# A change to a kernel

A Trainium2 kernel in raw Bass. Each change is traced through the code before it is run; then its result is given, and at the end why.

## The inputs

From the reference program:

~~~python
D_MODEL = 1024
BATCH = 1
SEQ = 2048
DEPTH = 1
CHUNK = 64
HEAD_DIM = 64
SB_WIDTH = D_MODEL // 2
N_SB_HEADS = SB_WIDTH // HEAD_DIM
POOL_WINDOWS = (2, 4, 8, 16)
N_POOL_GROUPS = len(POOL_WINDOWS)
POOL_WIDTH = D_MODEL // 2
POOL_GROUP_DIM = POOL_WIDTH // N_POOL_GROUPS
N_BRANCHES = 2
MIX_PROJ_WIDTH = 3 * SB_WIDTH + POOL_WIDTH + N_BRANCHES * D_MODEL
Q_BLOCK = 128
N_EXPERT_GROUPS = 4
EXPERTS_PER_GROUP = 8
N_EXPERTS = N_EXPERT_GROUPS * EXPERTS_PER_GROUP
TOP_K_INNER = 2
D_EXPERT = D_MODEL // 2
MOE_BLOCK = 256
N_MOD = 6
EPS = 1e-6
kernel_name = 'hybrid_stickbreak_pool_hmoe_block'
_drawn_inputs = setup_inputs
def setup_inputs(seed: int = 0) -> dict:
    key = jax.random.key(seed)
    ks = jax.random.split(key, 20)
    f32 = jnp.float32
    def nrm(k, shape, scale):
        return jax.random.normal(k, shape, f32) * scale
    L = DEPTH
    return {
        'x': nrm(ks[0], (BATCH, SEQ, D_MODEL), 1.0),
        'c': nrm(ks[1], (BATCH, D_MODEL), 1.0),
        'norm1_g': 1.0 + nrm(ks[2], (L, D_MODEL), 0.05),
        'norm2_g': 1.0 + nrm(ks[3], (L, D_MODEL), 0.05),
        'w_ada': nrm(ks[4], (L, D_MODEL, N_MOD * D_MODEL), 0.5 * D_MODEL ** -0.5),
        'b_ada': nrm(ks[5], (L, N_MOD * D_MODEL), 0.01),
        'w_in': nrm(ks[6], (L, D_MODEL, MIX_PROJ_WIDTH), D_MODEL ** -0.5),
        'pool_w': nrm(ks[7], (L, N_POOL_GROUPS, POOL_GROUP_DIM, POOL_GROUP_DIM), POOL_GROUP_DIM ** -0.5),
        'pool_scale': 1.0 + nrm(ks[8], (L, POOL_WIDTH), 0.1),
        'w_branch_sb': nrm(ks[9], (L, SB_WIDTH, D_MODEL), SB_WIDTH ** -0.5),
        'w_branch_pool': nrm(ks[10], (L, POOL_WIDTH, D_MODEL), POOL_WIDTH ** -0.5),
        'w_out': nrm(ks[11], (L, D_MODEL, D_MODEL), D_MODEL ** -0.5),
        'w_route_group': nrm(ks[12], (L, D_MODEL, N_EXPERT_GROUPS), D_MODEL ** -0.5),
        'b_route_group': nrm(ks[13], (L, N_EXPERT_GROUPS), 0.01),
        'w_route_expert': nrm(ks[14], (L, N_EXPERT_GROUPS, D_MODEL, EXPERTS_PER_GROUP), D_MODEL ** -0.5),
        'b_route_expert': nrm(ks[15], (L, N_EXPERT_GROUPS, EXPERTS_PER_GROUP), 0.01),
        'w_exp_gate': nrm(ks[16], (L, N_EXPERTS, D_MODEL, D_EXPERT), D_MODEL ** -0.5),
        'w_exp_up': nrm(ks[17], (L, N_EXPERTS, D_MODEL, D_EXPERT), D_MODEL ** -0.5),
        'w_exp_down': nrm(ks[18], (L, N_EXPERTS, D_EXPERT, D_MODEL), D_EXPERT ** -0.5),
        'norm_f_g': 1.0 + nrm(ks[19], (D_MODEL,), 0.05),
    }
def setup_inputs(seed=0):
    import zlib
    import numpy as np
    out = dict(_drawn_inputs(seed))
    spreads = {}
    factors = {'norm1_g': 4.256,
     'norm2_g': 3.151,
     'b_ada': 4.518,
     'pool_scale': 3.355,
     'b_route_group': 8.0,
     'b_route_expert': 8.0}
    for name, (base, spread) in spreads.items():
        noise = np.random.default_rng([zlib.crc32(name.encode()), seed]).standard_normal(out[name].shape)
        drawn = base * np.exp(spread * noise) if base else spread * noise
        out[name] = __import__('jax').numpy.asarray(drawn.astype(out[name].dtype))
    for name, factor in factors.items():
        out[name] = (out[name] * factor).astype(out[name].dtype)
    return out
~~~

## The kernel

This version passes the check below. Parts that the changes do not touch are left out, as marked.

~~~python
from contextlib import ExitStack
import concourse.bass as bass
from concourse import mybir
ALU = mybir.AluOpType
ACT = mybir.ActivationFunctionType
AX_X = mybir.AxisListType.X
F32 = mybir.dt.float32
I32 = mybir.dt.int32
U32 = mybir.dt.uint32
F32R = mybir.dt.float32r
ds = bass.ds
P = 128
SEQ, D = 2048, 1024
KD = D // P
TILES = SEQ // P
BANK = 512
HD = 64
SBW = D // 2
PAIRS = SBW // P
POOLW = D // 2
# ... lines 21 to 29 left out
K_OFF, V_OFF, P_OFF, GS_OFF, GP_OFF = SBW, 2 * SBW, 3 * SBW, 3 * SBW + POOLW, 3 * SBW + POOLW + D
# ... lines 31 to 79 left out
def modulation_phase(nc, ins, mod1, mod2, gate2):
    SLOTS_W, N = 3, 6 * D // BANK
    with ExitStack() as stack:
# ... lines 83 to 89 left out
        w_loaded = s.sems("w_loaded", SLOTS_W)
# ... lines 91 to 96 left out
        def _(sp):
# ... lines 98 to 101 left out
            with sp.Fori(0, N // SLOTS_W) as i:
                for u in range(SLOTS_W):
                    sp.wait_ge(product_done, i * SLOTS_W + u + 1)
                    sp.dma_start(w[:, u], w_ada[:, :, ds(i * (SLOTS_W * BANK) + u * BANK, BANK)]).then_inc(w_loaded[u], 16)
# ... lines 106 to 112 left out
        def _(pe):
            pe.sem_inc(product_done, SLOTS_W)
            pe.wait_ge(wide_done, KD)
            with pe.Fori(0, N // SLOTS_W) as i:
                for u in range(SLOTS_W):
                    pe.wait_ge(w_loaded[u], i * 16 + 16)
# ... lines 119 to 123 left out
        def _(dve):
# ... lines 125 to 134 left out
                dve.wait_ge(product_done, SLOTS_W + n + 1)
                out_row, at = (mod1, 0) if n * BANK < 2 * D else (mod2, 2 * D) if n * BANK < 5 * D else (gate2, 5 * D)
                part = out_row[:, n * BANK - at:(n + 1) * BANK - at]
                dve.tensor_tensor(part, part, out[:, n % SLOTS_W], ALU.add).then_inc(added, 1)
            dve.wait_ge(added, SLOTS_W + N)
            dve.wait_ge(g_loaded, 32)
            for j, scale in enumerate((mod1[:, D:2 * D], mod2[:, 2 * D:3 * D])):
                dve.scalar_tensor_tensor(scale, scale, 1.0, g[:, j], ALU.add, ALU.mult).then_inc(act_done, 1)
            dve.wait_ge(act_done, 3)
def norm1_phase(nc, ins, const, mod1, hT):
    with ExitStack() as stack:
        s = Scope(nc, stack, "n1")
        x, h = s.sb("x", [P, 2, D]), s.sb("h", [P, 2, D])
        junk = s.sb("junk", [P, D])
        ssq, rms, rstd = s.sb("ssq", [P, 2]), s.sb("rms", [P, 2]), s.sb("rstd", [P, 2])
        turned = s.ps("turned", [P, 2, KD * P])
        x_loaded = s.sems("x_loaded", 2)
        ssq_done, rms_done, rstd_done = s.sem("ssq_done"), s.sem("rms_done"), s.sem("rstd_done")
        scaled, turn_done, hT_done = s.sem("scaled"), s.sem("turn_done"), s.sem("hT_done")
        h_done = s.sem("h_done")
        shift, scale = mod1[:, 0:D], mod1[:, D:2 * D]
        block = stack.enter_context(nc.Block())
        @block.sync
        def _(sp):
            with sp.Fori(0, TILES // 2) as i:
                for u in range(2):
                    sp.wait_ge(scaled, 2 * i + u + 1)
                    sp.dma_start(x[:, u], ins["x"][0, ds(i * (2 * P) + u * P, P), :]).then_inc(x_loaded[u], 16)
        @block.scalar
        def _(act):
            def square(i, u):
                act.wait_ge(x_loaded[u], i * 16 + 16)
                act.activation(junk[:], x[:, u], ACT.Square, accum_out=ssq[:, u:u + 1]).then_inc(ssq_done, 1)
                act.wait_ge(ssq_done, 2 * i + u + 1)
                act.activation(rms[:, u:u + 1], ssq[:, u:u + 1], ACT.Sqrt, bias=const["eps"][:],
                               scale=1.0 / D).then_inc(rms_done, 1)
            def evacuate(i, u):
                act.wait_ge(turn_done, 2 * i + (u + 3))
                act.copy(hT[:, :, ds(i * (2 * P) + u * P, P)], turned[:, u].rearrange("p (k t) -> p k t", k=KD)).then_inc(hT_done, 1)
            act.sem_inc(hT_done, 2)
            square(0, 0)
            with act.Fori(0, TILES // 2 - 1) as i:
                square(i, 1)
                evacuate(i, 0)
                square(i + 1, 0)
                evacuate(i, 1)
            square(TILES // 2 - 1, 1)
            evacuate(TILES // 2 - 1, 0)
            evacuate(TILES // 2 - 1, 1)
            act.wait_ge(hT_done, 2 + TILES)
        @block.vector
        def _(dve):
            dve.sem_inc(scaled, 2)
            with dve.Fori(0, TILES // 2) as i:
                for u in range(2):
                    dve.wait_ge(rms_done, 2 * i + u + 1)
                    dve.reciprocal(rstd[:, u:u + 1], rms[:, u:u + 1]).then_inc(rstd_done, 1)
                    dve.wait_ge(rstd_done, 2 * i + u + 1)
                    dve.wait_ge(turn_done, 2 * i + u + 1)
                    dve.scalar_tensor_tensor(h[:, u], x[:, u], rstd[:, u:u + 1], scale, ALU.mult, ALU.mult).then_inc(scaled, 1)
                    dve.wait_ge(scaled, 2 * i + (u + 3))
                    dve.tensor_tensor(h[:, u], h[:, u], shift, ALU.add).then_inc(h_done, 1)
        @block.tensor
        def _(pe):
            pe.sem_inc(turn_done, 2)
            with pe.Fori(0, TILES // 2) as i:
                for u in range(2):
                    pe.wait_ge(h_done, 2 * i + u + 1)
                    pe.wait_ge(hT_done, 2 * i + u + 1)
                    for k in range(KD):
                        mm = pe.transpose(turned[:, u, k * P:(k + 1) * P], h[:, u, k * P:(k + 1) * P], const["ident"][:])
                    mm.then_inc(turn_done, 1)
def attention_phase(nc, ins, const, hT, o_dram):
    CHUNK = BANK // P
    CHUNKS = SEQ // BANK
    RING = 3
    steps = []
    for q in range(TILES):
        for k in range(q, TILES, CHUNK):
            steps.append((q, k, min(CHUNK, TILES - k), k == q, k + CHUNK >= TILES))
# ... lines 215 to 221 stand in the diff
        raw = s.sb("raw", [P, KD, P])
        w = [s.sb(f"w_{part}", [P, 3, KD, P], F32R) for part in PARTS]
        piece = [s.sb(f"piece_{part}", [P, RING, BANK], F32R) for part in PARTS]
        q_sides = [s.sb(f"q_sides{h}", [P, SEQ], F32R) for h in range(2)]
        k_twice = [s.sb(f"k_twice{h}", [P, SEQ], F32R) for h in range(2)]
        k_low = s.sb("k_low", [P, SEQ], F32R)
        vT = s.sb("vT", [P, SEQ + 1])
        dv = s.sb("dv", [P, TILES, P])
        stay = s.sb("stay", [P, 2, 2, BANK])
        prod = s.sb("prod", [P, 2, 2, BANK])
        dvT = prod[:, 0]
        prodT = [[s.sb(f"prodT{u}{h}", [P, BANK]) for h in range(2)] for u in range(2)]
        o = s.sb("o", [P, 2, P])
        z = s.ps("z", [P, 4, BANK])
        turned = s.ps("turned", [P, 2, BANK])
        acc = s.ps("acc", [P, 2, BANK])
        banks = ((z[:, 0], z[:, 1], z[:, 2]), (z[:, 3], turned[:, 0], turned[:, 1]))
        w_loaded, w_high, w_low, v_pad = s.sem("w_loaded"), s.sem("w_high"), s.sem("w_low"), s.sem("v_pad")
        piece_high, piece_low, piece_used = s.sem("piece_high"), s.sem("piece_low"), s.sem("piece_used")
        high_done, low_done = s.sem("high_done"), s.sem("low_done")
        dvT_done, dv_turned, dv_done = s.sem("dvT_done"), s.sem("dv_turned"), s.sem("dv_done")
        z_done, stay_done, prod_done = s.sem("z_done"), s.sem("stay_done"), s.sem("prod_done")
        turn_done, prodT_done, pv_done = s.sem("turn_done"), s.sem("prodT_done"), s.sem("pv_done")
        o_done, o_stored = s.sem("o_done"), s.sems("o_stored", 2)
        w_in = ins["w_in"][0].rearrange("(k p) n -> p k n", p=P)
        block = stack.enter_context(nc.Block())
        def at(g, n, h):
            return g * (2 * N) + (2 * n + h + 1)
        def side(h, other=False):
            a = HD * (1 - h if other else h)
            return slice(a, a + HD)
        @block.tensor
        def _(pe):
            pe.sem_inc(piece_used, RING)
            pe.wait_ge(v_pad, 1)
            with pe.Fori(0, PAIRS) as g:
                pe.wait_ge(w_low, g * 3 + 3)
                def turn_dv(c):
                    pe.wait_ge(dvT_done, g * CHUNKS + (c + 1))
                    if c >= 2:
                        pe.wait_ge(dv_done, g * CHUNKS + (c - 1))
                    for t in range(CHUNK):
                        mm = pe.transpose(acc[:, c % 2, t * P:(t + 1) * P], dvT[:, c % 2, t * P:(t + 1) * P], const["ident"][:])
                    mm.then_inc(dv_turned, 1)
                for c in range(CHUNKS):
                    if c >= 2:
                        pe.wait_ge(high_done, g * (7 * CHUNKS) + 7 * (c - 1))
                        pe.wait_ge(low_done, g * (4 * CHUNKS) + 4 * (c - 1))
                    for k in range(KD):
                        n = c * KD + k
                        pe.wait_ge(piece_low, g * PIECES + (n + 1))
                        for j in range(3):
                            for a, b in ((0, 0), (0, 1), (1, 0)):
                                mm = pe.matmul(banks[c % 2][j], w[a][:, j, k], piece[b][:, n % RING],
                                               start=(k == 0 and a + b == 0), stop=(k == KD - 1 and a == 1))
                        mm.then_inc(piece_used, 1)
                    if c >= 2:
                        if c == 2:
                            pe.wait_ge(o_done, g * TILES + 1)
                        turn_dv(c - 2)
                pe.wait_ge(high_done, g * (7 * CHUNKS) + 7 * (CHUNKS - 1))
                pe.wait_ge(low_done, g * (4 * CHUNKS) + 4 * (CHUNKS - 1))
                def scores(n):
                    q, k, m, _, _ = steps[n]
                    for h in range(2):
                        if n >= 2:
                            pe.wait_ge(stay_done, at(g, n - 2, h))
                        out, queries, keys = z[:, 2 * (n % 2) + h, 0:m * P], slice(q * P, (q + 1) * P), slice(k * P, (k + m) * P)
                        pe.matmul(out, q_sides[h][:, queries], k_twice[h][:, keys], start=True, stop=False)
                        pe.matmul(out, q_sides[h][side(h), queries], k_low[side(h), keys], start=False, stop=True).then_inc(z_done, 1)
                def turn(n):
                    m = steps[n][2]
                    for h in range(2):
                        pe.wait_ge(prod_done, at(g, n, h))
                        if n >= 1:
                            pe.wait_ge(prodT_done, at(g, n - 1, h))
                        for b in range(m):
                            mm = pe.transpose(turned[:, h, b * P:(b + 1) * P], prod[:, h, n % 2, b * P:(b + 1) * P],
                                              const["ident"][:])
                        mm.then_inc(turn_done, 1)
                def weigh(n):
                    q, k, m, first, last = steps[n]
                    for h in range(2):
                        if first and q:
                            pe.wait_ge(o_done, g * TILES + (q + 1))
                        pe.wait_ge(prodT_done, at(g, n, h))
                        if first:
                            pe.matmul(acc[:, h, 0:HD], vT[side(h), q * P:q * P + 1].to_broadcast([HD, P]),
                                      const["ident"][side(h), side(h)], start=True, stop=False)
                        for b in range(m):
                            mm = pe.matmul(acc[:, h, 0:HD], prodT[n % 2][h][:, b * P:(b + 1) * P],
                                           dv[:, k + b, h * HD:(h + 1) * HD], start=False, stop=(last and b == m - 1))
                        mm.then_inc(pv_done, 1)
                scores(0)
                pe.wait_ge(high_done, g * (7 * CHUNKS) + 7 * CHUNKS)
                pe.wait_ge(low_done, g * (4 * CHUNKS) + 4 * CHUNKS)
                turn_dv(CHUNKS - 2)
                turn_dv(CHUNKS - 1)
                pe.wait_ge(dv_done, g * CHUNKS + CHUNKS)
                for n in range(N):
                    if n + 1 < N:
                        scores(n + 1)
                    turn(n)
                    if n >= 1:
                        weigh(n - 1)
                weigh(N - 1)
        def projections(eng, g, split_piece, take):
            for n in range(RING, PIECES):
                if n % KD == RING and n > KD:
                    take(g, n // KD - 1)
                split_piece(g, n)
            take(g, CHUNKS - 1)
        def split_first(g, split_piece):
            for n in range(RING):
                split_piece(g, n)
        def columns(n):
# ... lines 338 to 347 stand in the diff
            def take(g, c):
                tokens = slice(c * BANK, (c + 1) * BANK)
                act.wait_ge(piece_used, g * PIECES + (RING + KD * (c + 1)))
                q_bank, k_bank, v_bank = banks[c % 2]
                for h in range(2):
                    act.copy(q_sides[h][side(h), tokens], q_bank[side(h)]).then_inc(high_done, 1)
                for h in range(2):
                    act.copy(k_twice[h][side(h), tokens], k_bank[side(h)]).then_inc(high_done, 1)
                for h in range(2):
                    act.copy(k_twice[h][side(h, other=True), tokens], k_bank[side(h)]).then_inc(high_done, 1)
                act.copy(vT[:, tokens], v_bank).then_inc(high_done, 1)
                if c >= 2:
                    copy_dv(g, c - 2)
# ... lines 361 to 367 stand in the diff
                def stays(n):
                    m = steps[n][2]
                    for h in range(2):
                        act.wait_ge(z_done, at(g, n, h))
                        if n >= 2:
                            act.wait_ge(prod_done, at(g, n - 2, h))
                        act.activation(stay[:, h, n % 2, 0:m * P], z[:, 2 * (n % 2) + h, 0:m * P], ACT.Sigmoid,
                                       scale=-HD ** -0.5).then_inc(stay_done, 1)
                stays(0)
# ... lines 377 to 385 stand in the diff
                    m = steps[n][2]
                    for h in range(2):
                        act.wait_ge(turn_done, at(g, n, h))
                        if n >= 2:
                            act.wait_ge(pv_done, at(g, n - 2, h))
                        act.copy(prodT[n % 2][h][:, 0:m * P], turned[:, h, 0:m * P]).then_inc(prodT_done, 1)
        @block.vector
# ... lines 393 to 402 stand in the diff
            def take(g, c):
                tokens = slice(c * BANK, (c + 1) * BANK)
                q_bank, k_bank, _ = banks[c % 2]
                dve.wait_ge(high_done, g * (7 * CHUNKS) + (7 * c + 2))
                for h in range(2):
                    low(q_sides[h][side(h, other=True), tokens], q_bank[side(h)], q_sides[h][side(h), tokens]).then_inc(low_done, 1)
                dve.wait_ge(high_done, g * (7 * CHUNKS) + (7 * c + 6))
                for h in range(2):
                    low(k_low[side(h), tokens], k_bank[side(h)], k_twice[h][side(h), tokens]).then_inc(low_done, 1)
                if c >= 1:
                    step_v(g, c - 1)
            def step_v(g, c):
                dve.wait_ge(high_done, g * (7 * CHUNKS) + 7 * min(c + 2, CHUNKS))
                if c >= 2:
                    dve.wait_ge(dv_turned, g * CHUNKS + (c - 1))
                dve.tensor_tensor(dvT[:, c % 2], vT[:, c * BANK + 1:(c + 1) * BANK + 1], vT[:, c * BANK:(c + 1) * BANK],
                                  ALU.subtract).then_inc(dvT_done, 1)
# ... lines 420 to 426 stand in the diff
                step_v(g, CHUNKS - 1)
                dve.wait_ge(dv_turned, g * CHUNKS + CHUNKS)
                def copy_o(q):
                    dve.wait_ge(pv_done, at(g, last_step[q], 1))
# ... lines 431 to 439 stand in the diff
                        if n >= 2:
                            dve.wait_ge(turn_done, at(g, n - 2, h))
                        start = 1.0
                        if n >= 1:
                            dve.wait_ge(prod_done, at(g, n - 1, h))
                        if not first:
                            start = prod[:, h, (n - 1) % 2, BANK - 1:BANK]
                        mask = const["causal"][:, 0:m * P] if first else const["causal"][:, P:P + 1].to_broadcast([P, m * P])
                        dve.tensor_tensor_scan(prod[:, h, n % 2, 0:m * P], stay[:, h, n % 2, 0:m * P], mask, start,
                                               ALU.mult, ALU.max).then_inc(prod_done, 1)
                    for q_done, n_done in last_step.items():
                        if n_done == n - 2:
                            copy_o(q_done)
                for q_done, n_done in last_step.items():
                    if n_done >= N - 2:
# ... lines 455 to 472 stand in the diff
            for u in range(2):
                sp.wait_ge(o_stored[u], 16 + 8 * TILES * PAIRS)
def pool_phase(nc, ins, const, hT, opT_dram):
    L = SEQ + PAD
    CH = SEQ // BANK
    with ExitStack() as stack:
        s = Scope(nc, stack, "pool")
        w = s.sb("w", [P, 2, KD, P])
        w2 = s.sb("w2", [P, GROUPS, P])
        p_scale = s.sb("p_scale", [P, GROUPS])
        pT = s.sb("pT", [P, 2, L])
        sums = s.sb("sums", [P, 2, L])
        mean = s.sb("mean", [P, 2, SEQ])
        inv = s.sb("inv", [P, PAD])
        opT = s.sb("opT", [P, SEQ])
        proj, mapped = s.ps("proj", [P, 4, BANK]), s.ps("mapped", [P, 4, BANK])
        w_loaded, small_loaded, filled = s.sems("w_loaded", 2), s.sem("small_loaded"), s.sem("filled")
        proj_done, pT_done, dve_done = s.sem("proj_done"), s.sem("pT_done"), s.sem("dve_done")
        mean_done, map_done, opT_done, stored = s.sem("mean_done"), s.sem("map_done"), s.sem("opT_done"), s.sem("stored")
        w_in = ins["w_in"][0].rearrange("(k p) n -> p k n", p=P)
        block = stack.enter_context(nc.Block())
        @block.sync
        def _(sp):
            sp.dma_start(w2[:], ins["pool_w"][0].rearrange("g c n -> c g n")).then_inc(small_loaded, 16)
            sp.dma_start(p_scale[:], ins["pool_scale"][0].rearrange("(g p) -> p g", p=P), allow_slow_non_contiguous=True).then_inc(small_loaded, 16)
            for g in range(GROUPS):
                if g >= 2:
                    sp.wait_ge(proj_done, CH * (g - 1))
                sp.dma_start(w[:, g % 2], w_in[:, :, P_OFF + g * P:P_OFF + (g + 1) * P]).then_inc(w_loaded[g % 2], 16)
            for g in range(GROUPS):
                sp.wait_ge(opT_done, CH * (g + 1))
                sp.dma_start(opT_dram[g * P:(g + 1) * P, :], opT[:]).then_inc(stored, 16)
            sp.wait_ge(stored, 16 * GROUPS)
        @block.tensor
        def _(pe):
            def project(g):
                pe.wait_ge(w_loaded[g % 2], 16 * (g // 2 + 1))
                for c in range(CH):
                    if g:
                        pe.wait_ge(pT_done, CH * (g - 1) + c + 1)
                    for k in range(KD):
                        mm = pe.matmul(proj[:, c], w[:, g % 2, k], hT[:, k, c * BANK:(c + 1) * BANK],
                                       start=(k == 0), stop=(k == KD - 1))
                    mm.then_inc(proj_done, 1)
            def map_group(g):
                if g == 0:
                    pe.wait_ge(small_loaded, 32)
                pe.wait_ge(mean_done, g + 1)
                for c in range(CH):
                    if g:
                        pe.wait_ge(opT_done, CH * (g - 1) + c + 1)
                    pe.matmul(mapped[:, c], w2[:, g], mean[:, g % 2, c * BANK:(c + 1) * BANK],
                              start=True, stop=True).then_inc(map_done, 1)
            for g in range(GROUPS):
                project(g)
                if g:
                    map_group(g - 1)
            map_group(GROUPS - 1)
        @block.scalar
        def _(act):
            def take(g):
                for c in range(CH):
                    act.wait_ge(proj_done, CH * g + c + 1)
                    if g >= 2:
                        act.wait_ge(mean_done, g - 1)
                    act.copy(pT[:, g % 2, c * BANK:(c + 1) * BANK], proj[:, c]).then_inc(pT_done, 1)
            def finish(g):
                if g == 0:
                    act.wait_ge(small_loaded, 32)
                else:
                    act.wait_ge(stored, 16 * g)
                for c in range(CH):
                    act.wait_ge(map_done, CH * g + c + 1)
                    act.mul(opT[:, c * BANK:(c + 1) * BANK], mapped[:, c], p_scale[:, g:g + 1]).then_inc(opT_done, 1)
            for g in range(GROUPS):
                take(g)
                if g:
                    finish(g - 1)
            finish(GROUPS - 1)
        @block.gpsimd
# ... lines 553 to 559 left out
        def _(dve):
# ... lines 561 to 567 left out
            for g, width in enumerate(WINDOWS):
# ... lines 569 to 583 left out
def branches_phase(nc, ins, const, hT, o_dram, opT_dram, mT_dram):
    NB, TB, KS = SEQ // BANK, BANK // P, SBW // P
    UNITS = 2 * KD
    with ExitStack() as stack:
        s = Scope(nc, stack, "mix")
        PARTS = ("high", "low")
# ... lines 590 to 599 left out
        w_loaded, o_loaded, op_loaded, stored = s.sems("w_loaded", 2), s.sems("o_loaded", 2), s.sems("op_loaded", 2), s.sem("stored")
        w_high, wg_low, w_low = s.sem("w_high"), s.sem("wg_low"), s.sem("w_low")
# ... lines 602 to 605 left out
        w_in = ins["w_in"][0].rearrange("(k p) n -> p k n", p=P)
# ... lines 607 to 610 left out
        def _(sp):
            with sp.Fori(0, NB) as b:
                with sp.Fori(0, KD) as d:
                    for j, (off, wbr) in enumerate(((GS_OFF, w_sb), (GP_OFF, w_pl))):
                        sp.wait_ge(w_low, b * UNITS + 2 * d + (j + 1))
                        sp.dma_start(raw_g[:, j], w_in[:, :, ds(d * P + off, P)]).then_inc(w_loaded[j], 16)
                        sp.dma_start(raw_b[:, j], wbr[:, :, ds(d * P, P)]).then_inc(w_loaded[j], 16)
        @block.gpsimd
        def _(pool):
            with pool.Fori(0, NB) as b:
                for t in range(TB):
                    pool.wait_ge(turn_done, b * TB + (t + 1))
                    pool.dma_start(o[:, t % 2], o_dram[ds(b * BANK + t * P, P), :]).then_inc(o_loaded[t % 2], 16)
                for k in range(KS):
                    pool.wait_ge(opT_low, b * KS + (k + 1))
                    pool.dma_start(op[:, k % 2], opT_dram[k * P:(k + 1) * P, ds(b * BANK, BANK)]).then_inc(op_loaded[k % 2], 16)
        @block.tensor
        def _(pe):
# ... lines 629 to 636 left out
            def unit(b, d, j, first, between=None):
                n = b * UNITS + 2 * d + j
                pe.wait_ge(w_low, n + 3)
# ... lines 640 to 688 left out
        def columns(b, k):
            return hT[:, k, b * BANK:(b + 1) * BANK] if isinstance(b, int) else hT[:, k, ds(b * BANK, BANK)]
        @block.scalar
        def _(act):
            def split(n, j, i):
                act.wait_ge(w_loaded[j], i * 32 + 32)
                act.wait_ge(branch_mm, n + 1)
                act.copy(wg[j][0][:], raw_g[:, j]).then_inc(w_high, 1)
                act.copy(wb[j][0][:], raw_b[:, j]).then_inc(w_high, 1)
            def split_hT(b):
                act.wait_ge(gate_mm, b * UNITS + 1)
                for k in range(KD):
                    act.copy(hTb[0][:, k], columns(b, k)).then_inc(hT_high, 1)
            def start(b):
                act.wait_ge(branch_mm, b * UNITS + 2)
                for t in range(TB):
                    act.wait_ge(turn_done, b * TB + (t + 3))
                    act.copy(oT[0][:, :, t * P:(t + 1) * P], turned[:, t % 2].rearrange("p (k t) -> p k t", k=KS)).then_inc(oT_high, 1)
                for k in range(KS):
                    act.wait_ge(op_loaded[k % 2], b * (8 * KS) + 16 * (k // 2 + 1))
                    act.copy(opT[0][:, k], op[:, k % 2]).then_inc(opT_high, 1)
# ... lines 710 to 714 left out
            def finish(b, d):
                act.wait_ge(mT_done, b * KD + d + 2)
                act.dma_start(mT_dram[ds(d * P, P) if not isinstance(d, int) else slice(d * P, (d + 1) * P), ds(b * BANK, BANK)],
# ... lines 718 to 725 left out
        def _(dve):
            def low(out, source, high, done):
                dve.tensor_tensor(out, source, high.bitcast(F32), ALU.subtract).then_inc(done, 1)
            def split(n, j, i):
                dve.wait_ge(w_high, 2 * n + 1)
                dve.tensor_tensor(wg[j][1][:], raw_g[:, j], wg[j][0][:].bitcast(F32), ALU.subtract).then_inc(wg_low, 1)
                dve.wait_ge(w_high, 2 * n + 2)
                dve.wait_ge(wg_low, n + 1)
                dve.tensor_tensor(wb[j][1][:], raw_b[:, j], wb[j][0][:].bitcast(F32), ALU.subtract).then_inc(w_low, 1)
            def split_hT(b):
                for k in range(KD):
                    dve.wait_ge(hT_high, b * KD + (k + 1))
                    low(hTb[1][:, k], columns(b, k), hTb[0][:, k], hT_low)
            def start(b):
                for t in range(TB):
                    dve.wait_ge(oT_high, b * TB + (t + 1))
                    low(oT[1][:, :, t * P:(t + 1) * P], turned[:, t % 2].rearrange("p (k t) -> p k t", k=KS),
                        oT[0][:, :, t * P:(t + 1) * P], oT_low)
                for k in range(KS):
                    dve.wait_ge(opT_high, b * KS + (k + 1))
                    low(opT[1][:, k], op[:, k % 2], opT[0][:, k], opT_low)
# ... lines 747 to 756 left out
            dve.sem_inc(w_low, 2)
# ... lines 758 to 763 left out
def output_phase(nc, ins, const, mod2, logits, mT_dram, x2_dram, h2_dram):
    with ExitStack() as stack:
        s = Scope(nc, stack, "out")
        PARTS = ("high", "low")
# ... lines 768 to 780 left out
        w_loaded, m_loaded, x_loaded, wr_loaded = s.sems("w_loaded", 2), s.sems("m_loaded", 2), s.sems("x_loaded", 2), s.sem("wr_loaded")
        w_high, w_low, m_high, m_low = s.sem("w_high"), s.sem("w_low"), s.sem("m_high"), s.sem("m_low")
# ... lines 783 to 792 left out
        def _(pool):
            def load(i, u):
                pool.wait_ge(m_low, 2 * i + (u + 1))
                pool.dma_start(raw_m[:, u], merged[:, :, ds(i * (2 * P) + u * P, P)]).then_inc(m_loaded[u], 16)
                pool.wait_ge(normed, 2 * i + (u + 1))
                pool.wait_ge(x2_stored[u], i * 16 + 16)
                pool.dma_start(x[:, u], ins["x"][0, ds(i * (2 * P) + u * P, P), :]).then_inc(x_loaded[u], 16)
            with pool.Fori(0, TILES // 2) as i:
                for u in range(2):
                    load(i, u)
        @block.sync
        def _(sp):
            for k in range(KD):
                if k >= 2:
                    sp.wait_ge(w_low, k - 1)
                sp.dma_start(raw_w[:, k % 2], w_out[:, k]).then_inc(w_loaded[k % 2], 16)
# ... lines 809 to 817 left out
            with sp.Fori(0, TILES // 2) as i:
                for u in range(2):
                    sp.wait_ge(x2_done, 2 * i + (u + 2))
                    sp.dma_start(x2_dram[ds(i * (2 * P) + u * P, P), :], x[:, u]).then_inc(x2_stored[u], 16)
                    sp.wait_ge(h_done, 2 * i + (u + 1))
                    sp.dma_start(h2_dram[ds(i * (2 * P) + u * P, P), :], h[:, u]).then_inc(h_stored[u], 16)
# ... lines 824 to 827 left out
        def _(pe):
            def project(i, u, first=False):
                pe.wait_ge(m_low, 2 * i + (u + 3))
                pe.wait_ge(gate_done, 2 * i + (u + 1))
                for k in range(KD):
                    if first:
                        pe.wait_ge(w_low, k + 1)
# ... lines 835 to 868 left out
        def _(act):
            def split(i, u):
                act.wait_ge(m_loaded[u], i * 16 + 16)
                act.wait_ge(proj_done, 2 * i + (u + 1))
                act.copy(mT[u][0][:], raw_m[:, u]).then_inc(m_high, 1)
# ... lines 874 to 879 left out
            def copy_hT(i, u):
                act.wait_ge(turn_done, 2 * i + (u + 3))
                act.wait_ge(route_done, 2 * i + (u + 1))
                act.copy(hT[u][:].rearrange("p k t -> p (k t)"), turned[:]).then_inc(hT_done, 1)
            act.sem_inc(hT_done, 1)
            split(0, 0)
            for k in range(KD):
                act.wait_ge(w_loaded[k % 2], 16 * (k // 2 + 1))
                act.copy(w[0][:, k], raw_w[:, k % 2]).then_inc(w_high, 1)
# ... lines 889 to 908 left out
        def _(dve):
            def low(out, source, high, done):
                dve.tensor_tensor(out, source, high.bitcast(F32), ALU.subtract).then_inc(done, 1)
            def split(i, u):
                dve.wait_ge(m_high, 2 * i + (u + 1))
                low(mT[u][1][:], raw_m[:, u], mT[u][0][:], m_low)
# ... lines 915 to 930 left out
            def take(i, u):
                dve.wait_ge(route_done, 2 * i + (u + 3))
                dve.tensor_tensor(logits[:, ds(2 * i + u, 1), :].rearrange("p a n -> p (a n)"), routed[:, u, 0:EG + NE],
# ... lines 934 to 940 left out
            for k in range(KD):
                dve.wait_ge(w_high, k + 1)
                low(w[1][:, k], raw_w[:, k % 2], w[0][:, k], w_low)
# ... lines 944 to 970 left out
def dispatch_phase(nc, const, logits, weight, slot, tables):
    T = TILES
    with ExitStack() as stack:
        s = Scope(nc, stack, "dsp")
        gl, el = logits[:, :, 0:EG], logits[:, :, EG:].rearrange("p t (g e) -> p t g e", g=EG)
        gmax, gsum, p_group, index = s.sb("gmax", [P, T, 1]), s.sb("gsum", [P, T, 1]), s.sb("p_group", [P, T, 1]), s.sb("index", [P, T, 1])
# ... lines 977 to 1000 left out
        def _(dve):
# ... lines 1002 to 1007 left out
            def first_best(values, top, n, hot_out):
# ... lines 1009 to 1012 left out
                step(dve.tensor_reduce(index[:], hot_out, AX_X, ALU.min))
                step(dve.tensor_scalar(index[:], index[:], float(n), None, ALU.add))
                step(dve.tensor_tensor(hot_out, places, index[:].to_broadcast([P, T, n]), ALU.is_equal))
# ... lines 1016 to 1103 left out
def experts_phase(nc, ins, const, gate2, tables, h2_dram, y_dram):
    ZERO_COLS = 256
    HALF = KD * F // 2
    PIECES = 6
    GATE, UP, DOWN = (0, 1), (2, 3), (4, 5)
    ON_POOL = (3, 5)
    with ExitStack() as stack:
        s = Scope(nc, stack, "moe")
        raw = s.sb("raw", [P, PIECES, HALF])
        high, low = s.sb("high", [P, PIECES, HALF], F32R), s.sb("low", [P, PIECES, HALF], F32R)
        row = [s.sb(f"row{u}", [P, 1], U32) for u in range(2)]
        h = [s.sb(f"h{u}", [P, D]) for u in range(2)]
        hT = [[s.sb(f"hT{u}_{part}", [P, KD, P], F32R) for part in ("high", "low")] for u in range(2)]
        sig, gated, act_h = s.sb("sig", [P, F]), s.sb("gated", [P, F]), s.sb("act_h", [P, F])
        act_hT = [s.sb(f"act_hT_{part}", [P, KF, P], F32R) for part in ("high", "low")]
# ... lines 1119 to 1140 left out
        def is_new(eng, n):
            return eng.value_load(tables["new"][0:1, ds(n, 1)], min_val=0, max_val=1) > 0
        def ordinal(eng, n):
            return eng.value_load(tables["ordinal"][0:1, ds(n, 1)], min_val=0, max_val=NE)
# ... lines 1145 to 1153 left out
        def _(sp):
            def load(n, pieces):
                with sp.If(is_new(sp, n)):
                    e = sp.value_load(tables["expert"][0:1, ds(n, 1)], min_val=0, max_val=NE - 1)
                    o = ordinal(sp, n)
                    for c in pieces:
                        sp.wait_ge(low_done[c], o)
                        sp.dma_start(raw[:, c], source[c][ds(e, 1), :, (c % 2) * HALF:(c % 2 + 1) * HALF].rearrange(
                            "e p n -> (e p) n")).then_inc(raw_loaded[c], 16)
            def work(n, u, i, first, last):
                load(n, DOWN)
                if not last:
                    load(n + 2, GATE + UP)
            load(0, GATE + UP)
            load(1, GATE + UP)
# ... lines 1169 to 1171 left out
            with sp.Fori(0, idle + 1) as n:
                sp.dma_start(y_dram[ds((BLOCKS - n) * P, P), :].rearrange("p (r n) -> p r n", n=ZERO_COLS),
# ... lines 1174 to 1176 left out
        def split_low(eng, c, o):
            eng.wait_ge(high_done[c], o)
            eng.tensor_tensor(low[:, c], raw[:, c], high[:, c].bitcast(F32), ALU.subtract).then_inc(low_done[c], 1)
        @block.gpsimd
        def _(pool):
            def gather(n, u, i):
                pool.wait_ge(turn_done, n + 1)
                pool.tensor_copy(row[u][:], tables["rows"][:, n:n + 1] if isinstance(n, int) else tables["rows"][:, ds(n, 1)]).then_inc(row_set, 1)
# ... lines 1185 to 1187 left out
            def split_down(n):
                with pool.If(is_new(pool, n)):
                    split_low(pool, DOWN[1], ordinal(pool, n))
            def work(n, u, i, first, last):
                if not first:
                    split_down(n - 1)
                if not last:
                    gather(n + 2, u, i + 1)
                    with pool.If(is_new(pool, n + 1)):
# ... lines 1197 to 1207 left out
        def _(pe):
            def product(out, x, pieces, cols):
                k_half = HALF // cols
                for c in range(cols // BANK):
                    for k in range(2 * k_half):
                        at = (k % k_half) * cols + c * BANK
                        w_high = high[:, pieces[k // k_half], at:at + BANK]
                        w_low = low[:, pieces[k // k_half], at:at + BANK]
                        to = out[:, c * BANK:(c + 1) * BANK]
                        pe.matmul(to, x[0][:, k], w_high, start=(k == 0), stop=False)
                        pe.matmul(to, x[0][:, k], w_low, start=False, stop=False)
                        mm = pe.matmul(to, x[1][:, k], w_high, start=False, stop=(k == 2 * k_half - 1))
# ... lines 1220 to 1266 left out
        def _(act):
            def split_high(c, o):
                act.wait_ge(raw_loaded[c], 16 * o)
                act.copy(high[:, c], raw[:, c]).then_inc(high_done[c], 1)
            def split_down(n):
                with act.If(is_new(act, n)):
# ... lines 1273 to 1276 left out
            def split_gate_up(n):
                with act.If(is_new(act, n)):
# ... lines 1279 to 1285 left out
            def copy_hT(n, u):
                act.wait_ge(turn_done, n + 3)
                act.wait_ge(up_done, n + 1)
                act.copy(hT[u][0][:].rearrange("p k t -> p (k t)"), turned[:]).then_inc(hT_high, 1)
            def copy_act_hT(n):
                act.wait_ge(turn2_done, n + 1)
                act.wait_ge(down_done, n + 2)
                act.copy(act_hT[0][:].rearrange("p k t -> p (k t)"), turned2[:]).then_inc(act_hT_high, 1)
            def store(n, u):
                act.wait_ge(y_done, n + 2)
                act.dma_start(y_dram[ds(n * P, P), :], y[:, u]).then_inc(stored[u], 16)
# ... lines 1297 to 1321 left out
        def _(dve):
            def split_down(n):
                with dve.If(is_new(dve, n)):
                    split_low(dve, DOWN[0], ordinal(dve, n))
            def split_piece(n, pieces):
                with dve.If(is_new(dve, n)):
# ... lines 1328 to 1375 left out
def final_phase(nc, ins, const, weight, slot, x2_dram, y_dram, out):
    with ExitStack() as stack:
# ... lines 1378 to 1389 left out
        def _(pool):
            for t in range(TILES):
                if t >= B:
                    pool.wait_ge(x3_done, t - B + 1)
                for j, y in enumerate((ya, yb)):
# ... lines 1395 to 1458 left out
            "before": s.sb("before", [P, P]), "ones": s.sb("ones", [P, P]), "causal": s.sb("causal", [P, BANK]),
# ... lines 1460 to 1481 left out
_INS = ["x", "c", "norm1_g", "norm2_g", "w_ada", "b_ada", "w_in", "pool_w", "pool_scale", "w_branch_sb",
        "w_branch_pool", "w_out", "w_route_group", "b_route_group", "w_route_expert", "b_route_expert",
        "w_exp_gate", "w_exp_up", "w_exp_down", "norm_f_g"]
def kernel(**inputs):
# ... lines 1486 to 1490 left out
    for name in _INS:
# ... lines 1492 to 1496 left out
        ins[name] = nc.dram_tensor(f"in_{name}", a.shape, mybir.dt.from_np(a.dtype), kind="ExternalInput").ap()
# ... lines 1498 to 1501 left out
~~~

## The check

Each version is built for the chip and then run in the instruction-level simulator with its race detector on. The run must end, and the outputs must be finite and agree with the reference within bounds. A version can fail by a data race, a semaphore race, a deadlock, NaN or inf, wrong values, a read of memory that it has not written, or a refusal by the build. The simulator fills memory that was never written with NaN and refuses most reads of bytes that still belong to an earlier tile.

## Change 1, to the kernel above

~~~diff
--- before.py
+++ after.py
@@ -215,7 +215,7 @@
     N = len(steps)
     PIECES = CHUNKS * KD
     last_step = {q: n for n, (q, _, _, _, last) in enumerate(steps) if last}
-    WEIGHTS_AT = 8
+    LOADS_AT, WEIGHTS_AT, PIECES_AT = (2, 10, 16), (8, 14, 20), 26
     with ExitStack() as stack:
         s = Scope(nc, stack, "att")
         PARTS = ("high", "low")
@@ -338,10 +338,15 @@
             return hT[:, n % KD, (n // KD) * BANK:(n // KD + 1) * BANK]
         @block.scalar
         def _(act):
-            def split_weights(i):
-                for j in range(3):
-                    act.wait_ge(w_loaded, i * 48 + 16 * (j + 1))
-                    act.copy(w[0][:, j], raw[:]).then_inc(w_high, 1)
+            def load_weights(i, j):
+                off = (0, K_OFF, V_OFF)[j]
+                if j or not isinstance(i, int):
+                    act.wait_ge(w_low, i * 3 + j)
+                act.dma_start(raw[:], w_in[:, :, off:off + P] if isinstance(i, int) else
+                              w_in[:, :, ds(i * P + off, P)]).then_inc(w_loaded, 16)
+            def split_weights(i, j):
+                act.wait_ge(w_loaded, i * 48 + 16 * (j + 1))
+                act.copy(w[0][:, j], raw[:]).then_inc(w_high, 1)
             def split_piece(g, n):
                 act.wait_ge(piece_used, g * PIECES + (n + 1))
                 act.copy(piece[0][:, n % RING], columns(n)).then_inc(piece_high, 1)
@@ -361,7 +366,9 @@
             def copy_dv(g, c):
                 act.wait_ge(dv_turned, g * CHUNKS + (c + 1))
                 act.copy(dv[:, c * CHUNK:(c + 1) * CHUNK].rearrange("p t n -> p (t n)"), acc[:, c % 2]).then_inc(dv_done, 1)
-            split_weights(0)
+            for j in range(3):
+                load_weights(0, j)
+                split_weights(0, j)
             split_first(0, split_piece)
             with act.Fori(0, PAIRS) as g:
                 projections(act, g, split_piece, take)
@@ -377,9 +384,14 @@
                 copy_dv(g, CHUNKS - 2)
                 copy_dv(g, CHUNKS - 1)
                 for n in range(N):
-                    if n == WEIGHTS_AT:
+                    if n in LOADS_AT:
                         with act.If(g < PAIRS - 1):
-                            split_weights(g + 1)
+                            load_weights(g + 1, LOADS_AT.index(n))
+                    if n in WEIGHTS_AT:
+                        with act.If(g < PAIRS - 1):
+                            split_weights(g + 1, WEIGHTS_AT.index(n))
+                    if n == PIECES_AT:
+                        with act.If(g < PAIRS - 1):
                             split_first(g + 1, split_piece)
                     if n + 1 < N:
                         stays(n + 1)
@@ -393,10 +405,9 @@
         def _(dve):
             def low(out, source, high):
                 return dve.tensor_tensor(out, source, high.bitcast(F32), ALU.subtract)
-            def split_weights(i):
-                for j in range(3):
-                    dve.wait_ge(w_high, i * 3 + (j + 1))
-                    low(w[1][:, j], raw[:], w[0][:, j]).then_inc(w_low, 1)
+            def split_weights(i, j):
+                dve.wait_ge(w_high, i * 3 + (j + 1))
+                low(w[1][:, j], raw[:], w[0][:, j]).then_inc(w_low, 1)
             def split_piece(g, n):
                 dve.wait_ge(piece_high, g * PIECES + (n + 1))
                 low(piece[1][:, n % RING], columns(n), piece[0][:, n % RING]).then_inc(piece_low, 1)
@@ -420,7 +431,8 @@
             dve.sem_inc(o_done, 1)
             dve.memset(vT[:, SEQ:SEQ + 1], 0.0).then_inc(v_pad, 1)
             dve.wait_ge(v_pad, 1)
-            split_weights(0)
+            for j in range(3):
+                split_weights(0, j)
             split_first(0, split_piece)
             with dve.Fori(0, PAIRS) as g:
                 projections(dve, g, split_piece, take)
@@ -431,9 +443,11 @@
                     dve.wait_ge(o_stored[q % 2], g * (8 * TILES) + 16 * (q // 2 + 1))
                     dve.tensor_copy(o[:, q % 2].rearrange("p (h n) -> p h n", h=2), acc[:, :, 0:HD]).then_inc(o_done, 1)
                 for n, (q, k, m, first, last) in enumerate(steps):
-                    if n == WEIGHTS_AT:
+                    if n in WEIGHTS_AT:
                         with dve.If(g < PAIRS - 1):
-                            split_weights(g + 1)
+                            split_weights(g + 1, WEIGHTS_AT.index(n))
+                    if n == PIECES_AT:
+                        with dve.If(g < PAIRS - 1):
                             split_first(g + 1, split_piece)
                     for h in range(2):
                         dve.wait_ge(stay_done, at(g, n, h))
@@ -455,18 +469,9 @@
                         copy_o(q_done)
         @block.sync
         def _(sp):
-            def load(g):
-                for j, off in enumerate((0, K_OFF, V_OFF)):
-                    if not isinstance(g, int) or j:
-                        sp.wait_ge(w_low, g * 3 + j)
-                    sp.dma_start(raw[:], w_in[:, :, off:off + P] if isinstance(g, int) else
-                                 w_in[:, :, ds(g * P + off, P)]).then_inc(w_loaded, 16)
             sp.sem_inc(o_stored[0], 16)
             sp.sem_inc(o_stored[1], 16)
-            load(0)
             with sp.Fori(0, PAIRS) as g:
-                with sp.If(g < PAIRS - 1):
-                    load(g + 1)
                 for q in range(TILES):
                     sp.wait_ge(o_done, g * TILES + (q + 2))
                     sp.dma_start(o_dram[q * P:(q + 1) * P, ds(g * P, P)], o[:, q % 2]).then_inc(o_stored[q % 2], 16)
~~~

### Trace

1. The hunks in order.
   - Constants: `WEIGHTS_AT = 8` becomes `LOADS_AT, WEIGHTS_AT, PIECES_AT = (2, 10, 16), (8, 14, 20), 26`.
   - Scalar helpers: new `load_weights(i, j)` issues the DMA into `raw`, waits on `w_low` and increments `w_loaded`. `split_weights(i, j)` now handles one part of `w[0]`.
   - Scalar prologue: load and split alternate for j = 0, 1, 2.
   - Scalar step loop: loads at 2, 10, 16, splits at 8, 14, 20, first pieces at 26, each under `If(g < PAIRS - 1)`.
   - Vector helper, prologue and step loop: per-part split of `w[1]` at 8, 14, 20 and pieces at 26.
   - Sync: `load` and its calls are removed. The o stores remain.

2. Number of steps. For q in 0..15 the count is ceil((16-q)/4): four q of 4, four of 3, four of 2, four of 1, so N = 16+12+8+4 = 40. Every named step up to 26 is below 40, and each appears once per group. All three parts and three pieces are therefore produced per group.

3. Prologue. Does it hang? ScalarE load(0,0) has no wait, since `j or not isinstance(i, int)` is false. `w_loaded` reaches 16, and split(0,0) waits for 0*48+16 = 16 and raises `w_high` to 1. VectorE waits `w_high >= 1` and raises `w_low` to 1. Load(0,1) waits `w_low >= 1`, split waits 32, and so on to `w_loaded` 48, `w_low` 3. VectorE's earlier instructions there are a `sem_inc`, a memset and a wait on its own `v_pad`. Nothing there needs ScalarE, so the chain advances.

4. Loop values at g = 0, i = 1. Load at step 2 waits `w_low >= 3`, already true. Split at 8 waits `w_loaded >= 64`, then `w_high` = 4. VectorE step 8 waits 4 and makes `w_low` 4. Load at 10 waits 1*3+1 = 4. Split at 14 waits 80, VectorE makes 5. Load at 16 waits 5, split at 20 waits 96, VectorE makes 6. PE at g = 1 waits `w_low >= 1*3+3 = 6`. At g = 2, i = 3, the last transfer, the loads wait 9, 10, 11, the splits wait 160, 176, 192, and PE at g = 3 waits 12. At g = 3 the `If` is false on both engines, and nothing waits beyond those counts.

5. Can VectorE step 8 and ScalarE step 8 block each other? VectorE at step 8 needs ScalarE to enter step 8. ScalarE's step 7 holds stays(8) and the copy for step 7. Stays(8) needs `z_done` of 8 and `prod_done` of 6. The copy needs turn(7), so `prod_done` of 7, which VectorE issued before step 8. PE between them runs scores(8), needing `stay_done` of 6, then turn(7). `weigh(6)` is issued in PE step 7 after turn(7) and needs `prodT_done` of 6. Nothing in that chain needs scan 8. The same reasoning with 13 and 14, 19 and 20, 25 and 26 gives the same shape, so no cycle.

6. Can a load wait for a VectorE step that ScalarE itself blocks? ScalarE step 10 waits for the VectorE split in step 8, whose only new need is `w_high` from ScalarE step 8. Completing ScalarE step 9 already requires `prod_done` of 9. Load 16 against split 14 is the same. Load 2 waits on a count reached before PE could project for this group. The PE wait `o_done` for a new q also matters: `weigh(8)` with q = 2 needs `o_done` 3 through copy_o(1) in VectorE step 9, which needs `weigh(7)` in PE step 8. The split in VectorE step 8 delays but does not invert these.

7. `raw` overwritten too early? Its readers are the ScalarE copy and the VectorE subtract. `low(w[1][:, j], raw[:], w[0][:, j]).then_inc(w_low, 1)` completes after `w_high` j+1 was seen, and that increment sits on the ScalarE copy. A load waiting on `w_low` thus follows both reads. The wait sits in front of the DMA on the issuing sequencer, and the Trainium skill's DMA page says semaphore waits happen there, before dispatch. First load of a new group: `w_low >= 3(g+1)` covers part 2's readers.

8. Two DMAs sharing `w_loaded`? The skill's DMA page warns that two in flight on one semaphore can fill each other's counts. Load j+1 waits for `w_low` of part j, which follows the ScalarE wait on the full 16 of load j. Only one is in flight; the warned case does not arise. VectorE reads `raw` after `w_high`, which follows that same wait.

9. `w[0][:, j]` and `w[1][:, j]` rewritten under readers? VectorE's reads of `w[0]` for group g ended at `w_low` 3(g+1), now awaited directly by ScalarE at step 2. This replaces the removed path through sync and `w_loaded`. PE's reads ended with the last projection; ScalarE's take of chunk 3 waits `piece_used >= g*32 + 3 + 32`. VectorE learns it through `high_done` from that take, before its step loop. Later steps only widen the gap.

10. First pieces at 26. With i = 1, ScalarE `split_piece` waits `piece_used >= 33, 34, 35`; the counter stands at 3+32 = 35 after group 0. `piece_high` becomes 33..35 and VectorE answers with `piece_low` 33..35 at its step 26. Reads of `piece[0]` by VectorE for the old contents precede `piece_low`, which PE awaited before `piece_used`. The next group's `projections` begins at n = RING = 3, so nothing is skipped or doubled.

11. Legality and shapes. `raw` and its source are both [128, 8, 128] fp32, an uncast copy with contiguous 512-byte runs. The skill gives ScalarE-issued DMA as HWDGE, fit for plain loads. `w_in` is defined in the phase before the blocks. The dynamic `ds(i * P + off, P)` tops out at 3*128+1024+127 = 1535, inside the projection width. No memory is added.

12. Sync's leftovers: it still waits `o_done` and ends on `o_stored` only. The last `w_loaded` increment is awaited by ScalarE's split, so no load outlives the phase. The removed waits on `w_low` all reappear on ScalarE.

13. Weighing: the riskiest new access is the ScalarE-issued overwrite of `raw`, closed by `act.wait_ge(w_low, i * 3 + j)`. The second is the interleaving of splits with the step pipeline, which stays acyclic. No fault is met, so the forecast is that the version passes.

Verdict before the run: it passes the check (chance of passing: 92 in 100).

### Result

The version passed the check.

## Why change 1 passed

A near version deadlocked:

~~~text
DeadlockException: Deadlock detected!
simulate(): machine quiescent with 6 timeline(s) still parked — deadlock:
  Core 0: DVE waits for SP, SP waits for DVE.
  The program has branches, so an instruction said to be still to come may never run.
  Core 0: DVE is stuck at I-3438 (TensorCopy, kernel.py:434): att_o_stored0 (Sem144) is 16 and must be >= 32. SP I-3901 (DMACopy, kernel.py:476) would add 16, but comes 5 instructions after I-9116, where SP is stuck; 7 more instructions would add to it.
[cut]
~~~

From that version to this one:

~~~diff
--- before.py
+++ after.py
@@ -216,5 +216,5 @@
     PIECES = CHUNKS * KD
     last_step = {q: n for n, (q, _, _, _, last) in enumerate(steps) if last}
-    WEIGHTS_AT, PIECES_AT = (8, 14, 20), 26
+    LOADS_AT, WEIGHTS_AT, PIECES_AT = (2, 10, 16), (8, 14, 20), 26
     with ExitStack() as stack:
         s = Scope(nc, stack, "att")
@@ -339,4 +339,10 @@
         @block.scalar
         def _(act):
+            def load_weights(i, j):
+                off = (0, K_OFF, V_OFF)[j]
+                if j or not isinstance(i, int):
+                    act.wait_ge(w_low, i * 3 + j)
+                act.dma_start(raw[:], w_in[:, :, off:off + P] if isinstance(i, int) else
+                              w_in[:, :, ds(i * P + off, P)]).then_inc(w_loaded, 16)
             def split_weights(i, j):
                 act.wait_ge(w_loaded, i * 48 + 16 * (j + 1))
@@ -362,4 +368,5 @@
                 act.copy(dv[:, c * CHUNK:(c + 1) * CHUNK].rearrange("p t n -> p (t n)"), acc[:, c % 2]).then_inc(dv_done, 1)
             for j in range(3):
+                load_weights(0, j)
                 split_weights(0, j)
             split_first(0, split_piece)
@@ -378,4 +385,7 @@
                 copy_dv(g, CHUNKS - 1)
                 for n in range(N):
+                    if n in LOADS_AT:
+                        with act.If(g < PAIRS - 1):
+                            load_weights(g + 1, LOADS_AT.index(n))
                     if n in WEIGHTS_AT:
                         with act.If(g < PAIRS - 1):
@@ -460,16 +470,7 @@
         @block.sync
         def _(sp):
-            def load(g):
-                for j, off in enumerate((0, K_OFF, V_OFF)):
-                    if not isinstance(g, int) or j:
-                        sp.wait_ge(w_low, g * 3 + j)
-                    sp.dma_start(raw[:], w_in[:, :, off:off + P] if isinstance(g, int) else
-                                 w_in[:, :, ds(g * P + off, P)]).then_inc(w_loaded, 16)
             sp.sem_inc(o_stored[0], 16)
             sp.sem_inc(o_stored[1], 16)
-            load(0)
             with sp.Fori(0, PAIRS) as g:
-                with sp.If(g < PAIRS - 1):
-                    load(g + 1)
                 for q in range(TILES):
                     sp.wait_ge(o_done, g * TILES + (q + 2))
~~~

The weak place is the loop of waits between the weight loads and the `o` stores. The parts are now split at VectorE steps 8, 14 and 20, and each load j >= 1 waits for the previous part's `w_low`. At step 13 VectorE also runs copy_o(2), since `last_step[2]` is 11. In group 0 that waits for `o_stored[0]` >= 16*(2//2+1) = 32, which is the initial 16 plus the store of q = 0.

In the near version sync ran `load(g + 1)` before any store. Its third load needs `w_low` >= 1*3+2 = 5, raised only by VectorE's split at step 14. VectorE was stuck before that, at the TensorCopy I-3438, with `o_stored0` at 16. The store I-3901 stood behind I-9116, where SP was parked. The message does not say what I-9116 is; likely it is that `w_low` wait.

Here sync has only `sp.wait_ge(o_done, ...)` and the stores, so store q = 0 goes out once copy_o(0) has run. The loads sit on ScalarE at 2, 10 and 16, after the VectorE splits they need (steps 8 and 14) and before the splits they feed. `act.wait_ge(w_low, i * 3 + j)` still guards `raw`. The message shows the rule: the store comes after the instruction where SP is stuck, so it cannot be issued.

The trace in hindsight. The forecast was right. Steps 5 and 6 decided it for the new ScalarE loads, step 7 for the overwrite of `raw`. The gap is `o_stored`: step 6 names copy_o(1) and step 12 says sync keeps only the `o_done` waits and the stores, but no step tests copy_o(2)'s wait for 32 at VectorE step 13, nor says that moving the loads off sync frees the stores. That is the cycle the near version met. The pass settles in the simulator that the splits and loads, interleaved with the step pipeline, neither deadlock nor race; a chip run is not run.

To carry over. When loads that share one buffer are spread over a pipeline's steps, check what else stands behind their waits on the issuing queue: a store there may be what the consumer needs before it reaches the step that frees the buffer.
